# A change to a kernel

A Trainium2 kernel in Tile for eight cores. Each change is traced through the code before it is run; then its result is given, and at the end why.

## The inputs

From the reference program:

~~~python
D_MODEL = 1024
BATCH = 1
SEQ = 1024
DEPTH = 2
SSD_HEAD_DIM = 64
SSD_WIDTH = D_MODEL
SSD_HEADS = SSD_WIDTH // SSD_HEAD_DIM
SSD_GROUPS = 4
SSD_STATE = 128
SSD_CONV = 4
SSD_CHUNK = 128
SSD_CONV_CH = SSD_WIDTH + 2 * SSD_GROUPS * SSD_STATE
DA_QK_DIM = 64
DA_V_DIM = 128
DA_HEADS = D_MODEL // DA_V_DIM
DA_QK_WIDTH = DA_HEADS * 2 * DA_QK_DIM
DA_WIDTH = DA_HEADS * DA_V_DIM
Q_BLOCK = 128
REL_BUCKETS = 32
REL_MAX_DIST = 128
EVEN_SPLITS = (SSD_WIDTH, SSD_CONV_CH, SSD_HEADS, DA_QK_WIDTH, DA_QK_WIDTH, DA_WIDTH, DA_WIDTH)
EVEN_IN = sum(EVEN_SPLITS)
EVEN_MIX = SSD_WIDTH + DA_WIDTH
HG_HEAD_DIM = 128
HG_WIDTH = 2 * D_MODEL
HG_HEADS = HG_WIDTH // HG_HEAD_DIM
HG_CHUNK = 16
ODD_IN = 4 * HG_WIDTH
N_EVEN = (DEPTH + 1) // 2
N_ODD = DEPTH // 2
EPS = 1e-6
kernel_name = "ssd_diffattn_hgrn2_hybrid"
_first_inputs = setup_float32
_narrow_inputs = setup_float32
~~~

The reference program's inputs, by name, type and shape, before any split over the cores:

~~~text
x: bfloat16 [1, 1024, 1024]
norm_w: bfloat16 [2, 1024]
final_norm_w: bfloat16 [1024]
rel_bias: bfloat16 [32, 8]
even_w_in: bfloat16 [1, 1024, 7184]
even_w_out: bfloat16 [1, 2048, 1024]
conv_w: bfloat16 [1, 4, 2048]
conv_b: bfloat16 [1, 2048]
dt_bias: bfloat16 [1, 16]
A_log: bfloat16 [1, 16]
D_skip: bfloat16 [1, 16]
ssd_norm_w: bfloat16 [1, 1024]
lambda_q1: bfloat16 [1, 64]
lambda_k1: bfloat16 [1, 64]
lambda_q2: bfloat16 [1, 64]
lambda_k2: bfloat16 [1, 64]
subln_w: bfloat16 [1, 128]
odd_w_in: bfloat16 [1, 1024, 8192]
odd_w_out: bfloat16 [1, 2048, 1024]
hgrn_lower_bounds: bfloat16 [2, 2048]
hgrn_norm_w: bfloat16 [1, 128]
~~~

## The kernel

This version passes the check below. Parts that the changes do not touch are left out, as marked.

~~~python
import math
import ml_dtypes
import numpy as np
import concourse.bass as bass
from concourse import mybir
BF = mybir.dt.bfloat16
F32 = mybir.dt.float32
ALU = mybir.AluOpType
AF = mybir.ActivationFunctionType
AX = mybir.AxisListType
ALL = [list(range(8))]
MESH = ("core_a", "core_b", "hbm")
NEG = -1.0e30
EPS = 1e-6
def input_shard_spec():
    return {
        "rel_bias": (None, MESH),
        "dt_bias": (None, MESH),
        "A_log": (None, MESH),
        "D_skip": (None, MESH),
        "hgrn_lower_bounds": (None, MESH),
    }
def _bucket(n):
    if n < 16:
        return n
    v = 16 + int(np.float32(np.log(np.float32(n) / np.float32(16))) / np.float32(math.log(8)) * np.float32(16))
    return min(v, 31)
def _constants():
    p = np.arange(128)
    ident = np.eye(128)
# ... lines 31 to 37 left out
    cb = np.concatenate([ident, anti, tri, neg, np.tile(att, (1, 8)), keep], axis=1)
# ... lines 39 to 47 left out
def kernel(tc, ins, outs):
    nc = tc.nc
    V, S, G, T = nc.vector, nc.scalar, nc.gpsimd, nc.tensor
# ... lines 51 to 61 left out
    with st:
        cp = st.enter_context(tc.sbuf_pool(name="cp", bufs=1))
        pp = st.enter_context(tc.psum_pool(name="pp", bufs=1))
        dp = st.enter_context(tc.tile_pool(name="dp", bufs=1, space=bass.MemoryType.DRAM))
        def psA(dt=F32, n=1024):
            return pp.tile([128, n], dt, name="psA", tag="A", bufs=2)
        def psB(dt=F32, n=512):
            return pp.tile([128, n], dt, name="psB", tag="B", bufs=4)
        pid = sync.partition_id()
        grp = nc.s_assert_within(pid >> 1, 0, 3, skip_runtime_bounds_check_because="partition_id is in range(8)")
        cb = cp.tile([128, 1536], BF, name="cb")
        ident, anti, tri, neg = (cb[:, i * 128:(i + 1) * 128] for i in range(4))
# ... lines 74 to 76 left out
        p0 = lp.enter_context(tc.sbuf_pool(name="p0", bufs=1))
        xt = [p0.tile([128, 1024], BF, name="xt%d" % i, tag="xt%d" % i) for i in range(8)]
        W = {n: p0.tile([128, 8, 130 if n == "v" else 128], BF, name="w" + n, tag="w" + n) for n in "qkvgzxbc"}
        S.preload_act_table_set("natural_log_exp_and_others")
        rows = cp.tile([16, 128], BF, name="rows")
        rows2 = cp.tile([32, 128], BF, name="rows2")
        V.memset(rows2[:], 0.0)
        cst = cp.tile([128, 4], F32, name="cst")
        V.memset(cst[:, 0:1], EPS)
        V.memset(cst[:, 1:2], 1.0)
        eps_c, one_c = cst[:, 0:1], cst[:, 1:2]
        onesb = cp.tile([128, 128], BF, name="onesb")
# ... lines 89 to 95 left out
        def ldw(n, off):
            sync.dma_start(out=W[n][:, :, 0:128], in_=w_in[:, :, bass.ds(off, 128)])
# ... lines 98 to 114 left out
        tab = cp.tile([33, 1], BF, name="tab")
        V.memset(tab[32:33, :], 1.0)
        sync.dma_start(out=tab[0:32, :], in_=ins["rel_bias"])
        oh = cp.tile([33, 384], BF, name="oh")
        sync.dma_start(out=oh[:], in_=oh_d[:, :])
        sync.dma_start(out=cb[:, 128:512], in_=cb_d[:, 128:512])
        hv = cp.tile([128, 3, 2], BF, name="hv")
# ... lines 122 to 125 left out
        lamv = cp.tile([128, 4, 64], BF, name="lamv")
# ... lines 127 to 130 left out
        fw = cp.tile([128, 1024], BF, name="fw")
        xo = cp.tile([128, 1024], BF, name="xo")
        sync.dma_start(out=xo[:], in_=x[0, bass.ds(pid * 128, 128), :])
        wo = cp.tile([128, 16, 1024], BF, name="wo", tag="wo")
# ... lines 135 to 137 left out
        w2 = cp.tile([128, 8, 4, 256], BF, name="w2")
        for sct in (1, 2, 0, 3):
# ... lines 140 to 142 left out
        att = [cp.tile([128, 8, 128], BF, name="att%d" % h) for h in range(2)]
        kz = [cp.tile([128, 8, 2, 128], BF, name="kz%d" % h) for h in range(2)]
        qz = [cp.tile([128, 1024], BF, name="qz%d" % h) for h in range(2)]
        raw = {n: p0.tile([128, 1027], BF, name="raw" + n) for n in "xbc"}
# ... lines 147 to 152 left out
        cols = cp.tile([128, 48], F32, name="cols")
# ... lines 154 to 160 left out
        uT = p0.tile([128, 8, 1024], BF, name="uT")
        def hs(hh):
            return slice(hh * 512, (hh + 1) * 512)
        rstd = p0.tile([128, 3, 8], F32, name="rstd")
        rhl = p0.tile([128, 2, 8], BF, name="rhl")
        Rb = p0.tile([128, 1024], F32, name="Rb")
        def xstat(hh):
            for j in range(hh * 4, hh * 4 + 4):
                junk = p0.tile([128, 1024], BF, name="junk", tag="junk", bufs=2)
                if j % 4 == 3:
                    S.activation(junk[:], xt[j][:], AF.Square, accum_out=rstd[:, 0, j:j + 1])
                else:
                    V.scalar_tensor_tensor(junk[:], xt[j][:], 1.0, xt[j][:], ALU.mult, ALU.mult,
                                           accum_out=rstd[:, 0, j:j + 1])
        def xrstd(hh):
            sl = slice(hh * 4, hh * 4 + 4)
            S.activation(rstd[:, 1, sl], rstd[:, 0, sl], AF.Ln, scale=1.0 / 1024, bias=eps_c)
            S.activation(rstd[:, 2, sl], rstd[:, 1, sl], AF.Exp, scale=-0.5)
            V.tensor_copy(rhl[:, 0, sl], rstd[:, 2, sl])
            V.tensor_tensor(rhl[:, 1, sl], rstd[:, 2, sl], rhl[:, 0, sl], ALU.subtract)
        def xbcast(hh):
            ps = psB()
            for j in range(4):
                for e in range(2):
                    T.matmul(ps[:, j * 128:(j + 1) * 128], lhsT=rhl[:, e, hh * 4 + j:hh * 4 + j + 1].to_broadcast([128, 128]),
                             rhs=ident, start=(e == 0), stop=(e == 1))
            V.tensor_copy(Rb[:, hs(hh)], ps[:])
        def xtrans(hh):
            for k in range(8):
                tp = psB(BF, 512)
                for j in range(4):
                    T.transpose(tp[:, j * 128:(j + 1) * 128], xt[hh * 4 + j][:, k * 128:(k + 1) * 128], ident)
                dst = uT[:, k, hh * 512:(hh + 1) * 512]
                if k % 4 == 3:
                    V.tensor_scalar(dst, tp[:], n0(k), None, ALU.mult)
                else:
                    S.activation(dst, tp[:], AF.Copy, scale=n0(k))
        def proj(w, hh, evac):
            ps = psB()
            for k in range(8):
                T.matmul(ps[:], lhsT=w[:, k, 0:128], rhs=uT[:, k, hs(hh)], start=(k == 0), stop=(k == 7))
            evac(ps)
        qT = p0.tile([128, 1024], BF, name="qT")
        kT = p0.tile([128, 1024], BF, name="kT")
        vt = p0.tile([128, 8, 128], BF, name="vt")
        dtr = p0.tile([128, 8, 2], F32, name="dtr")
        def projv(i):
            ps = psB()
            pv = ps[:, 0:260].rearrange("p (a b) -> p a b", b=130)
            for j in range(2):
                for k in range(8):
                    T.matmul(pv[:, j, :], lhsT=uT[:, k, (2 * i + j) * 128:(2 * i + j + 1) * 128], rhs=W["v"][:, k, :],
                             start=(k == 0), stop=(k == 7))
            for j in range(2):
                rc = rstd[:, 2, 2 * i + j:2 * i + j + 1]
                S.activation(vt[:, 2 * i + j, :], pv[:, j, 0:128], AF.Copy, scale=rc)
                V.scalar_tensor_tensor(dtr[:, 2 * i + j, :], pv[:, j, 128:130], rc, hv[:, 0, :], ALU.mult, ALU.add)
        def evq(hh):
            return lambda ps: V.scalar_tensor_tensor(qT[:, hs(hh)], ps[:], 0.125, Rb[:, hs(hh)], ALU.mult, ALU.mult)
        def evk(hh):
            return lambda ps: V.tensor_tensor(kT[:, hs(hh)], ps[:], Rb[:, hs(hh)], ALU.mult)
        nlam = cp.tile([128, 1], F32, name="nlam")
        hank = cp.tile([128, 256], BF, name="hank")
        fl = lambda t: t[:].rearrange("p a b -> p (a b)")
        oT = p0.tile([128, 1024], BF, name="oT")
        yb = cp.tile([128, 8, 128], BF, name="yb")
        gr = p0.tile([128, 1024], BF, name="gr")
        zr = p0.tile([128, 1024], BF, name="zr")
        sw8 = p0.tile([128, 1], F32, name="sw8")
        def attn_scores(i):
            n = (i + 1) * 128
            nm = p0.tile([128, 8], F32, name="nm", tag="nm", bufs=3)
            Ps = []
            pss = [psA(), psA()]
            for b0 in range(0, n, 512):
                b1 = min(b0 + 512, n)
                segs = [j for j in (i - 1, i) if j >= 0 and b0 <= j * 128 < b1]
                for c in range(2):
                    cs_ = slice(c * 64, c * 64 + 64)
                    T.matmul(pss[c][:, b0:b1], lhsT=qT[cs_, i * 128:(i + 1) * 128], rhs=kT[cs_, b0:b1],
                             start=True, stop=(not segs))
                for c in range(2):
                    for j in segs:
                        hc = (j - i + 1) * 128
                        T.matmul(pss[c][:, j * 128:(j + 1) * 128], lhsT=anti, rhs=hank[:, hc:hc + 128],
                                 start=False, stop=(j == segs[-1]))
            for c in range(2):
                V.tensor_reduce(nm[:, c:c + 1], pss[c][:, 0:n], axis=AX.X, op=ALU.max, negate=True)
                P = p0.tile([128, 1024], BF, name="P", tag="P", bufs=4)
                S.activation(P[:, 0:n], pss[c][:, 0:n], AF.Exp, bias=nm[:, c:c + 1], accum_out=nm[:, 2 + c:3 + c])
                Ps.append(P)
            return nm, Ps
        def attn_finish(i, nm, Ps):
            V.reciprocal(nm[:, 4:6], nm[:, 2:4])
            d0 = p0.tile([128, 128], BF, name="d0", tag="d0", bufs=2)
            d1 = p0.tile([128, 128], BF, name="d1", tag="d1", bufs=2)
            V.tensor_scalar(d0[:], ident, nm[:, 4:5], None, ALU.mult)
            V.tensor_scalar(d1[:], ident, nm[:, 5:6], nlam[:], ALU.mult, ALU.mult)
            wT = p0.tile([128, 8, 128], BF, name="wT", tag="wT", bufs=2)
            for j0 in range(0, i + 1, 4):
                j1 = min(j0 + 4, i + 1)
                ps = psB()
                for j in range(j0, j1):
                    o_ = ps[:, (j - j0) * 128:(j - j0 + 1) * 128]
                    T.matmul(o_, lhsT=Ps[0][:, j * 128:(j + 1) * 128], rhs=d0[:], start=True, stop=False)
                    T.matmul(o_, lhsT=Ps[1][:, j * 128:(j + 1) * 128], rhs=d1[:], start=False, stop=True)
                dst = wT[:, j0:j1, :].rearrange("p a b -> p (a b)")
                if j0 == 0:
                    V.tensor_copy(dst, ps[:, 0:(j1 - j0) * 128])
                else:
                    S.activation(dst, ps[:, 0:(j1 - j0) * 128], AF.Copy)
                yield 0.12 * (j1 - j0)
            po = psB()
            for j in range(i + 1):
                T.matmul(po[:, 0:128], lhsT=vt[:, j, :], rhs=wT[:, j, :], start=(j == 0), stop=(j == i))
            V.tensor_copy(oT[:, i * 128:(i + 1) * 128], po[:, 0:128])
            yield 0.06 * (i + 1)
        def attn_norm(hh):
            osq = p0.tile([128, 512], BF, name="osq", tag="osq", bufs=2)
            S.activation(osq[:], oT[:, hs(hh)], AF.Square)
            ssp = psB()
            T.matmul(ssp[:], lhsT=onesb[:], rhs=osq[:], start=True, stop=True)
            lnv = p0.tile([128, 512], F32, name="lnv", tag="lnv", bufs=2)
            S.activation(lnv[:], ssp[:], AF.Ln, scale=1.0 / 128, bias=eps_c)
            rs = p0.tile([128, 512], BF, name="rs", tag="rs", bufs=2)
            S.activation(rs[:], lnv[:], AF.Exp, scale=-0.5)
            V.tensor_tensor(rs[:], rs[:], gr[:, hs(hh)], ALU.mult)
            V.scalar_tensor_tensor(fl(yb)[:, hs(hh)], oT[:, hs(hh)], sw8[:], rs[:], ALU.mult, ALU.mult)
        def gen_attn():
            pend = None
            for i in range(7, -1, -1):
                r = attn_scores(i)
                yield 0.12 * (i + 1) + 0.25
                if pend is not None:
                    yield from attn_finish(*pend)
                pend = (i,) + r
            yield from attn_finish(*pend)
        dts = p0.tile([128, 8, 2], F32, name="dts")
        tmp = p0.tile([128, 8, 2], F32, name="tmp")
        aex = p0.tile([128, 2], F32, name="aex")
        av = p0.tile([128, 8, 2], F32, name="av")
        ahi = p0.tile([128, 8, 2], BF, name="ahi")
        alo = p0.tile([128, 8, 2], BF, name="alo")
        csl = p0.tile([128, 2, 16], F32, name="csl")
        ncs = p0.tile([128, 8, 2], F32, name="ncs")
        dst_ = p0.tile([128, 16], F32, name="dst_")
        dtd = p0.tile([128, 16], F32, name="dtd")
        gex = p0.tile([128, 8, 2], F32, name="gex")
        grep = p0.tile([128, 2, 64, 8], F32, name="grep")
        ya = cp.tile([128, 8, 128], BF, name="ya")
        ra = cp.tile([128, 8, 128], BF, name="ra")
        rb = cp.tile([128, 8, 128], BF, name="rb")
        def a2a(src, dst):
            with tc.collective(replica_groups=ALL, shared_outs=[dst[:]], sems=1) as cc:
                (r,) = cc.sems
                inc = cc.remote_dma_broadcast_einops(dst[:], src[:], remote_sem=r, rearrange="R P S F -> S P R F")
                cc.wait_inc(r, inc, acquire=[dst[:]])
        L = [p0.tile([128, 1024], BF, name="L%d" % h, tag="xt%d" % h) for h in range(2)]
        E = [p0.tile([128, 1024], BF, name="E%d" % h, tag="xt%d" % (2 + h)) for h in range(2)]
        def evr(n, hh):
            d_ = raw[n][:, 3 + hh * 512:3 + (hh + 1) * 512]
            return lambda ps: V.tensor_tensor(d_, ps[:], Rb[:, hs(hh)], ALU.mult)
        def silu_exp(t, hh):
            tt = t[:, hs(hh)]
            e = p0.tile([128, 512], F32, name="se", tag="se", bufs=2)
            V.tensor_scalar(e[:], tt, -1.0, 80.0, ALU.mult, ALU.min)
            S.activation(e[:], e[:], AF.Exp)
            S.activation(e[:], e[:], AF.Ln, bias=one_c)
            sg = p0.tile([128, 512], BF, name="sg", tag="sgt", bufs=2)
            S.activation(sg[:], e[:], AF.Exp, scale=-1.0)
            V.tensor_tensor(tt, tt, sg[:], ALU.mult)
        dgs = []
        def mkdg():
            for ti in range(3):
                dg = p0.tile([128, 4, 128], BF, name="dg%d" % ti)
                for k in range(4):
                    V.tensor_scalar(dg[:, k, :], ident, cw(ti, k), None, ALU.mult)
                dgs.append(dg)
        cv = {n: p0.tile([128, 1024], BF, name="cv" + n, tag="xt%d" % (4 + i)) for i, n in enumerate("xbc")}
        def conv(n, hh):
            ti = "xbc".index(n)
            ps = psB()
            for k in range(4):
                T.matmul(ps[:], lhsT=dgs[ti][:, k, :], rhs=raw[n][:, hh * 512 + k:hh * 512 + k + 512],
                         start=(k == 0), stop=(k == 3))
            S.activation(cv[n][:, hs(hh)], ps[:], AF.Silu, bias=cbias(ti))
        xsT, bT, cT = cv["x"], cv["b"], cv["c"]
        X = p0.tile([128, 16, 64], BF, name="X", tag="wb")
        Xd = p0.tile([128, 16, 64], BF, name="Xd", tag="wx")
        bt = p0.tile([128, 8, 128], BF, name="bt", tag="wc")
        def gen_qk():
            for hh in range(2):
                proj(W["q"], hh, evq(hh))
                yield 2.1
                proj(W["k"], hh, evk(hh))
                yield 2.1
        def gen_ssd1():
            V.scalar_tensor_tensor(tmp[:], dtr[:], -1.0, dtr[:], ALU.mult, ALU.min)
            S.activation(tmp[:], tmp[:], AF.Exp)
            S.activation(tmp[:], tmp[:], AF.Ln, bias=one_c)
            V.scalar_tensor_tensor(dts[:], dtr[:], 0.0, tmp[:], ALU.max, ALU.add)
            S.activation(aex[:], hv[:, 1, :], AF.Exp)
            V.scalar_tensor_tensor(av[:], dts[:], -1.0, aex[:].unsqueeze(1).to_broadcast([128, 8, 2]),
                                   ALU.mult, ALU.mult)
            V.tensor_copy(ahi[:], av[:])
            V.tensor_tensor(alo[:], av[:], ahi[:], ALU.subtract)
            yield 0.1
            csp = psB()
            T.matmul(csp[:, 0:16], lhsT=tri, rhs=fl(ahi), start=True, stop=False)
            T.matmul(csp[:, 0:16], lhsT=tri, rhs=fl(alo), start=False, stop=True)
            T.matmul(csp[:, 16:32], lhsT=onesb[:], rhs=fl(ahi), start=True, stop=False)
            T.matmul(csp[:, 16:32], lhsT=onesb[:], rhs=fl(alo), start=False, stop=True)
            V.tensor_copy(csl[:].rearrange("p a b -> p (a b)"), csp[:, 0:32])
            V.tensor_scalar(ncs[:].rearrange("p a b -> p (a b)"), csl[:, 0, :], -1.0, None, ALU.mult)
            V.tensor_tensor(dst_[:], csl[:, 1, :], csl[:, 0, :], ALU.subtract)
            S.activation(dst_[:], dst_[:], AF.Exp)
            V.tensor_tensor(dtd[:], dst_[:], fl(dts), ALU.mult)
            S.activation(fl(gex), csl[:, 1, :], AF.Exp)
            V.memset(gex[:, 0, :], 0.0)
            for h in range(2):
                G.tensor_copy(grep[:, h, :, :], gex[:, :, h].unsqueeze(1).to_broadcast([128, 64, 8]))
            yield 0.3
            for h in range(2):
                for hh in range(2):
                    ps = psB()
                    T.matmul(ps[:].rearrange("p (a b) -> p a b", b=128), lhsT=ident,
                             rhs=neg.unsqueeze(1).to_broadcast([128, 4, 128]), start=True, stop=False)
                    for j in range(4):
                        c = hh * 4 + j
                        o_ = ps[:, j * 128:(j + 1) * 128]
                        T.matmul(o_, lhsT=ahi[:, c, h:h + 1].to_broadcast([128, 128]), rhs=tri, start=False, stop=False)
                        T.matmul(o_, lhsT=alo[:, c, h:h + 1].to_broadcast([128, 128]), rhs=tri, start=False,
                                 stop=(j == 3))
                    for j in range(4):
                        c = hh * 4 + j
                        S.activation(L[h][:, c * 128:(c + 1) * 128], ps[:, j * 128:(j + 1) * 128], AF.Exp,
                                     bias=ncs[:, c, h:h + 1])
                    yield 0.8
            for h in range(2):
                for hh in range(2):
                    ps = psB()
                    for j in range(4):
                        c = hh * 4 + j
                        o_ = ps[:, j * 128:(j + 1) * 128]
                        T.matmul(o_, lhsT=ahi[:, c, h:h + 1].to_broadcast([128, 128]), rhs=tri, start=True, stop=False)
                        T.matmul(o_, lhsT=alo[:, c, h:h + 1].to_broadcast([128, 128]), rhs=tri, start=False, stop=True)
                    S.activation(E[h][:, hs(hh)], ps[:], AF.Exp)
                    yield 0.6
            tx = psB(BF, 1024)
            for c in range(8):
                T.transpose(tx[:, c * 128:(c + 1) * 128], xsT[:, c * 128:(c + 1) * 128], ident)
            txv = tx[:].rearrange("p (a b) -> p a b", b=64)
            V.tensor_tensor(Xd[:], txv, dtd[:].unsqueeze(2).to_broadcast([128, 16, 64]), ALU.mult)
            V.tensor_tensor(X[:], txv, fl(dts).unsqueeze(2).to_broadcast([128, 16, 64]), ALU.mult)
            yield 0.5
            tb = psB(BF, 1024)
            for c in range(8):
                T.transpose(tb[:, c * 128:(c + 1) * 128], bT[:, c * 128:(c + 1) * 128], ident)
            S.activation(bt[:].rearrange("p a b -> p (a b)"), tb[:], AF.Copy)
            yield 0.5
            for hh in range(2):
                cbp = psB()
                for j in range(4):
                    c = hh * 4 + j
                    cs_ = slice(c * 128, (c + 1) * 128)
                    T.matmul(cbp[:, j * 128:(j + 1) * 128], lhsT=bT[:, cs_], rhs=cT[:, cs_], start=True, stop=True)
                for h in range(2):
                    V.tensor_tensor(L[h][:, hs(hh)], cbp[:], L[h][:, hs(hh)], ALU.mult)
                yield 0.3
            for h in range(2):
                G.tensor_tensor(E[h][:, 128:1024], cT[:, 128:1024], E[h][:, 128:1024], ALU.mult)
        hp = []
        def gen_ssd2():
            for k in range(8):
                G.tensor_scalar(w2[:, k, :, :], w2[:, k, :, :], n1(k), 0.0, ALU.mult, ALU.add)
            prev = p0.tile([128, 128, 8], BF, name="prev", tag="wk")
# ... lines 437 to 445 left out
            dd = p0.tile([128, 128], BF, name="dd")
            dcol = p0.tile([128, 1], F32, name="dcol")
# ... lines 448 to 454 left out
            for hh in range(2):
# ... lines 456 to 462 left out
                for j in range(4):
                    c = hh * 4 + j
                    cs_ = slice(c * 128, (c + 1) * 128)
                    for h in range(2):
                        if c > 0:
                            T.matmul(yps[h * 64:h * 64 + 64, j * 128:(j + 1) * 128], lhsT=prev[:, h * 64:h * 64 + 64, c - 1],
                                     rhs=E[h][:, cs_], start=False, stop=False)
                T.matmul(yps[:], lhsT=dd[:], rhs=xsT[:, hs(hh)], start=False, stop=True)
                V.tensor_tensor(fl(ya)[:, hs(hh)], yps[:], zr[:, hs(hh)], ALU.mult)
                yield 1.6
            a2a(ya, ra)
            for hh in range(2):
                proj(W["g"], hh, lambda ps, hh=hh: V.tensor_tensor(gr[:, hs(hh)], ps[:], Rb[:, hs(hh)], ALU.mult))
                yield 2.1
                silu_exp(gr, hh)
            hp.extend([psB(), psB()])
            for d in range(8):
                T.matmul(hp[d // 4][:, d % 4 * 128:(d % 4 + 1) * 128], lhsT=xo[:, d * 128:(d + 1) * 128], rhs=ident,
                         start=(d % 4 == 0), stop=False, skip_group_check=True)
            asq = p0.tile([128, 8, 128], BF, name="asq", tag="xt7")
            V.tensor_tensor(asq[:], ra[:], ra[:], ALU.mult)
            sp1 = psB()
            for k in range(8):
                T.matmul(sp1[:, 0:128], lhsT=onesb[:], rhs=asq[:, k, :], start=(k == 0), stop=(k == 7))
            lr = p0.tile([128, 128], F32, name="lr")
            S.activation(lr[:], sp1[:, 0:128], AF.Ln, scale=1.0 / 1024, bias=eps_c)
            rr = p0.tile([128, 128], BF, name="rr")
            S.activation(rr[:], lr[:], AF.Exp, scale=-0.5)
            V.tensor_tensor(ra[:], ra[:], rr[:].unsqueeze(1).to_broadcast([128, 8, 128]), ALU.mult)
            yield 1.0
            for d in range(8):
# ... lines 494 to 497 left out
                yield 0.55
        def interleave(a, b, ta, tb):
            da = db = 0.0
            la, lb = True, True
            while la or lb:
                if la and (not lb or da / ta <= db / tb):
                    try:
                        da += next(a)
                    except StopIteration:
                        la = False
                else:
                    try:
                        db += next(b)
                    except StopIteration:
                        lb = False
# ... lines 513 to 527 left out
        tps2 = psB(BF, 128)
        T.transpose(tps2[:, 0:32], rows2[:, :], ident[0:32, 0:32])
        V.tensor_copy(cols[:, 16:48], tps2[:, 0:32])
        mkdg()
# ... lines 532 to 535 left out
        conv("b", 0)
        proj(W["c"], 1, evr("c", 1))
        conv("c", 0)
        conv("x", 1)
        conv("b", 1)
        conv("c", 1)
        S.preload_act_table_set("natural_log_exp_and_others")
        bps = psB()
        T.matmul(bps[0:1, 0:384], lhsT=tab[:, :], rhs=oh[:, :], start=True, stop=True)
        vb = cp.tile([1, 384], BF, name="vb")
        V.tensor_copy(vb[:], bps[0:1, 0:384])
        vd = dp.tile([1, 384], BF, name="vd")
        G.dma_start(out=vd[:, :], in_=vb[:])
        vda = vd[:, :]
        hsrc = bass.AP(tensor=vda.tensor, offset=vda.offset, ap=[[1, 128], [1, 256]])
        G.dma_start(out=hank[:], in_=hsrc)
        for i in range(4):
            projv(i)
        for k in range(8):
            G.tensor_scalar(wo[:, k, :], wo[:, k, :], sn(k), 0.0, ALU.mult, ALU.add)
        lm = cp.tile([128, 2, 64], F32, name="lm")
        V.tensor_tensor(lm[:], lamv[:, 0::2, :], lamv[:, 1::2, :], ALU.mult)
        ls = cp.tile([128, 4], F32, name="ls")
        V.reduce_sum(ls[:, 0:2], lm[:], axis=AX.X)
        S.activation(ls[:, 2:4], ls[:, 0:2], AF.Exp)
        V.scalar_tensor_tensor(nlam[:], ls[:, 3:4], -0.2, ls[:, 2:3], ALU.add, ALU.subtract)
        V.tensor_scalar(sw8[:], subw, 0.8, None, ALU.mult)
        interleave(gen_qk(), gen_ssd1(), 8.4, 7.0)
        interleave(gen_attn(), gen_ssd2(), 13.0, 22.0)
        attn_norm(1)
        attn_norm(0)
        a2a(yb, rb)
        lp.close()
        p1 = st.enter_context(tc.sbuf_pool(name="p1", bufs=1, reuse_waits="tile"))
        hT = cp.tile([128, 8, 128], BF, name="hT")
        hsq = p1.tile([128, 8, 128], BF, name="hsq")
        for d in range(8):
            o_ = hp[d // 4][:, d % 4 * 128:(d % 4 + 1) * 128]
            for k in range(8):
                T.matmul(o_, lhsT=wo[:, 8 + k, d * 128:(d + 1) * 128], rhs=rb[:, k, :], start=False, stop=(k == 7),
                         skip_group_check=True)
            if d % 4 == 3:
                hh = d // 4
# ... lines 579 to 583 left out
        lr2 = p1.tile([128, 128], F32, name="lr2")
        S.activation(lr2[:], sp2[:, 0:128], AF.Ln, scale=1.0 / 1024, bias=eps_c)
        r2 = p1.tile([128, 128], F32, name="r2")
        S.activation(r2[:], lr2[:], AF.Exp, scale=-0.5)
        us = p1.tile([128, 8, 128], BF, name="us")
# ... lines 589 to 591 left out
        uN = [p1.tile([128, 8, 2, 128], BF, name="uN%d" % i) for i in range(4)]
        with tc.collective(replica_groups=ALL, shared_outs=[u[:] for u in uN], sems=4) as cc:
# ... lines 594 to 598 left out
            for i in range(4):
                cc.wait_inc(cc.sems[i], incs[i], acquire=[uN[i][:]])
        def u2(k, hh):
            return uN[k // 2][:, hh * 4:(hh + 1) * 4, k % 2, :]
        S.preload_act_table_set("silu_and_others")
        cc2 = p1.tile([128, 10], F32, name="cc2")
# ... lines 605 to 609 left out
        th = [p1.tile([128, 1024], F32, name="th%d" % h) for h in range(2)]
        sq_ = [p1.tile([128, 1024], BF, name="sq%d" % h) for h in range(2)]
        sg_ = [p1.tile([128, 1024], BF, name="sg%d" % h) for h in range(2)]
        vt2 = p1.tile([128, 8, 256], BF, name="vt2")
        def proj2(sct, h, hh, evac):
            ps = psB()
            for k in range(8):
                T.matmul(ps[:].rearrange("p (a b) -> p a b", b=128), lhsT=w2[:, k, sct, h * 128:(h + 1) * 128],
                         rhs=u2(k, hh), start=(k == 0), stop=(k == 7))
            evac(ps)
        fpsl = [(h, hh, psB()) for h in range(2) for hh in range(2)]
        for k2 in range(4):
            for h, hh, ps in fpsl:
                for k in (2 * k2, 2 * k2 + 1):
                    T.matmul(ps[:].rearrange("p (a b) -> p a b", b=128), lhsT=w2[:, k, 1, h * 128:(h + 1) * 128],
                             rhs=u2(k, hh), start=(k == 0), stop=(k == 7))
        for h, hh, ps in fpsl:
            S.activation(th[h][:, hs(hh)], ps[:], AF.Tanh, scale=0.5)
        wo2 = cp.tile([128, 16, 1024], BF, name="wo2", tag="wo")
        wo2_src = ins["odd_w_out"][0].rearrange("(k p) c -> p k c", p=128)
        for i in range(4):
            nc.scalar.dma_start(out=wo2[:, i * 4:(i + 1) * 4, :], in_=wo2_src[:, i * 4:(i + 1) * 4, :])
        S.preload_act_table_set("natural_log_exp_and_others")
        ch = lambda t: t[:].rearrange("p (a b) -> p a b", b=64)
        kk, b_, g_, d_, eq, ek, kt, R, grp2, qt, rs2, o2, yo, ro = ([None, None] for _ in range(14))
        def gate_a(h):
            kk[h] = p1.tile([128, 1024], BF, name="kk%d" % h, tag="kk%d" % h)
            V.tensor_scalar(kk[h][:], th[h][:], cc2[:, 6 + h:7 + h], cc2[:, 4 + h:5 + h], ALU.mult, ALU.add)
            b_[h] = p1.tile([128, 1024], F32, name="b%d" % h)
            for hh in range(2):
                S.activation(th[h][:, hs(hh)], th[h][:, hs(hh)], AF.Ln, scale=cc2[:, 4 + h:5 + h], bias=cc2[:, 8 + h:9 + h])
                V.tensor_tensor_scan(b_[h][:, hs(hh)], keepm, th[h][:, hs(hh)], 0.0, ALU.mult, ALU.add)
        def gate_b(h):
            bm = ch(b_[h])[:, :, 31:32]
            bl = ch(b_[h])[:, :, 63:64]
            d_[h] = p1.tile([128, 1024], F32, name="d%d" % h)
            ek[h] = p1.tile([128, 1024], BF, name="ek%d" % h, tag="ek%d" % h)
            eq[h] = p1.tile([128, 1024], BF, name="eq%d" % h, tag="eq%d" % h)
            kt[h] = p1.tile([128, 1024], BF, name="kt%d" % h)
            g_[h] = p1.tile([128, 16], F32, name="g%d" % h)
            V.memset(g_[h][:, 15:16], 0.0)
            gt = p1.tile([128, 15, 1], F32, name="gt%d" % h)
            for hh in range(2):
                sl = slice(hh * 8, hh * 8 + 8)
                V.tensor_tensor(ch(d_[h])[:, sl, :], ch(b_[h])[:, sl, :], bm[:, sl, :].to_broadcast([128, 8, 64]), ALU.subtract)
                V.tensor_scalar(d_[h][:, hs(hh)], d_[h][:, hs(hh)], 80.0, -80.0, ALU.min, ALU.max)
                S.activation(ek[h][:, hs(hh)], d_[h][:, hs(hh)], AF.Exp, scale=-1.0)
                V.tensor_tensor(kt[h][:, hs(hh)], kk[h][:, hs(hh)], ek[h][:, hs(hh)], ALU.mult)
            V.tensor_tensor(gt[:], bl[:, 0:15, :], bm[:, 0:15, :], ALU.subtract)
            V.tensor_tensor(gt[:], gt[:], bm[:, 1:16, :], ALU.add)
            S.activation(g_[h][:, 0:15], gt[:].rearrange("p a b -> p (a b)"), AF.Exp)
            grp2[h] = p1.tile([128, 32, 16], F32, name="grp2%d" % h)
            G.tensor_copy(grp2[h][:], g_[h][:].unsqueeze(1).to_broadcast([128, 32, 16]))
            S.activation(eq[h][:], d_[h][:], AF.Exp)
        def trk(h):
            ktp = psB(BF, 1024)
            for c in range(8):
                T.transpose(ktp[:, c * 128:(c + 1) * 128], kt[h][:, c * 128:(c + 1) * 128], ident)
            ktv = ktp[:].rearrange("p (a b) -> p a b", b=128)
            V.tensor_copy(kz[h][0:64, :, 0, :], ktv[0:64])
            V.tensor_copy(kz[h][64:128, :, 1, :], ktv[64:128])
        def states(h, vqs):
            if R[h] is None:
                R[h] = p1.tile([128, 128, 16], BF, name="R%d" % h)
            for vq in vqs:
                ps = psB()
                psv = ps[:].rearrange("p (v c) -> p v c", c=16)
                for c in range(16):
                    T.matmul(psv[:, :, c], lhsT=kz[h][:, c // 2, c % 2, :],
                             rhs=vt2[:, c // 2, h * 128 + vq * 32:h * 128 + vq * 32 + 32], start=True, stop=True)
                V.tensor_tensor_scan(
                    R[h][:, vq * 32:vq * 32 + 32, :].rearrange("p v c -> p (v c)"), ps[:],
                    grp2[h][:].rearrange("p v c -> p (v c)"), 0.0, ALU.add, ALU.mult)
        def qside(h):
            qt[h] = p1.tile([128, 1024], BF, name="qt%d" % h)
            V.tensor_tensor(qt[h][:], sq_[h][:], eq[h][:], ALU.mult)
            V.tensor_copy(ch(qz[h])[:, :, 32:64], ch(qt[h])[:, :, 32:64])
        def attm_(h):
            ap_ = psB()
            for c in range(16):
                b0 = c * 64
                for s in range(2):
                    po = (c % 2) * 64 + s * 32
                    T.matmul(ap_[po:po + 32, (c // 2) * 64:(c // 2) * 64 + 64],
                             lhsT=kt[h][:, b0 + s * 32:b0 + s * 32 + 32],
                             rhs=(qt[h] if s == 0 else qz[h])[:, b0:b0 + 64], start=True, stop=True)
            apv = ap_[:].rearrange("p (a b) -> p a b", b=64)
            V.tensor_tensor(att[h][0:64, :, 0:64], apv[0:64], attm[0:64], ALU.mult)
            V.tensor_tensor(att[h][64:128, :, 64:128], apv[64:128], attm[64:128], ALU.mult)
        ops = [None, None]
        def outm(h):
            ops[h] = psA()
            for j in range(8):
                T.matmul(ops[h][:, j * 128:(j + 1) * 128], lhsT=vt2[:, j, h * 128:(h + 1) * 128], rhs=att[h][:, j, :],
                         start=True, stop=False)
                for c in (2 * j, 2 * j + 1):
                    if c > 0:
                        T.matmul(ops[h][:, c * 64:(c + 1) * 64], lhsT=R[h][:, :, c - 1], rhs=qt[h][:, c * 64:(c + 1) * 64],
                                 start=False, stop=(c % 2 == 1))
            o2[h] = p1.tile([128, 1024], BF, name="o2%d" % h, tag="ek%d" % h)
        def onorm(h):
            yo[h] = cp.tile([128, 8, 128], BF, name="yo%d" % h)
            rs2[h] = p1.tile([128, 1024], BF, name="rs2%d" % h, tag="kk%d" % h)
            for hh in range(2):
                ps = psB()
                T.matmul(ps[:], lhsT=onesb[:], rhs=o2[h][:, hs(hh)], start=True, stop=True)
                S.activation(d_[h][:, hs(hh)], ps[:], AF.Ln, scale=1.0 / 128, bias=eps_c)
                S.activation(rs2[h][:, hs(hh)], d_[h][:, hs(hh)], AF.Exp, scale=-0.5)
                V.tensor_tensor(rs2[h][:, hs(hh)], rs2[h][:, hs(hh)], sg_[h][:, hs(hh)], ALU.mult)
                V.scalar_tensor_tensor(fl(yo[h])[:, hs(hh)], ops[h][:, hs(hh)], hnw, rs2[h][:, hs(hh)], ALU.mult, ALU.mult)
            ro[h] = cp.tile([128, 8, 128], BF, name="ro%d" % h)
            a2a(yo[h], ro[h])
        def projv2(i):
            ps = psB()
            for j in range(2):
                for k in range(8):
                    T.matmul(ps[:, j * 256:(j + 1) * 256], lhsT=uN[k // 2][:, 2 * i + j, k % 2, :], rhs=w2[:, k, 2, :],
                             start=(k == 0), stop=(k == 7))
            S.activation(vt2[:, 2 * i:2 * i + 2, :].rearrange("p a b -> p (a b)"), ps[:], AF.Copy)
        gate_a(0)
        projv2(0)
# ... lines 731 to 736 left out
        S.preload_act_table_set("silu_and_others")
        def evs(t, hh):
            return lambda ps: S.activation(t[:, hs(hh)], ps[:], AF.Silu)
        def evg(t, hh):
            def f(ps):
                tt = t[:, hs(hh)]
                V.tensor_copy(tt, ps[:])
                e = p1.tile([128, 512], F32, name="se", tag="se", bufs=2)
                V.tensor_scalar(e[:], tt, -1.0, 80.0, ALU.mult, ALU.min)
                S.activation(e[:], e[:], AF.Exp)
                S.activation(e[:], e[:], AF.Ln, bias=one_c)
                sg = p1.tile([128, 512], BF, name="sg", tag="sgt", bufs=2)
                S.activation(sg[:], e[:], AF.Exp, scale=-1.0)
                V.tensor_tensor(tt, tt, sg[:], ALU.mult)
            return f
        proj2(0, 0, 0, evs(sq_[0], 0))
        proj2(0, 0, 1, evs(sq_[0], 1))
        qside(0)
        trk(0)
        proj2(0, 1, 0, evs(sq_[1], 0))
        states(0, (0, 1))
        proj2(0, 1, 1, evs(sq_[1], 1))
        qside(1)
        states(0, (2, 3))
        attm_(0)
        trk(1)
        S.preload_act_table_set("natural_log_exp_and_others")
        proj2(3, 0, 0, evg(sg_[0], 0))
        proj2(3, 0, 1, evg(sg_[0], 1))
        outm(0)
        S.activation(o2[0][:], ops[0][:], AF.Square)
        attm_(1)
        states(1, (0, 1))
        proj2(3, 1, 0, evg(sg_[1], 0))
        states(1, (2, 3))
        proj2(3, 1, 1, evg(sg_[1], 1))
        onorm(0)
        outm(1)
        S.activation(o2[1][:], ops[1][:], AF.Square)
        onorm(1)
        fps = psA()
        for hh in range(2):
            for d in range(4):
                T.matmul(fps[:, hh * 512 + d * 128:hh * 512 + (d + 1) * 128], lhsT=hT[:, hh * 4 + d, :], rhs=ident,
                         start=(d == 0), stop=False, skip_group_check=True)
        for h in range(2):
            for hh in range(2):
# ... lines 784 to 786 left out
        fj = p1.tile([128, 1024], BF, name="fj", tag="eq0")
        fs = p1.tile([128, 5], F32, name="fs")
        for hh in range(2):
# ... lines 790 to 793 left out
        fin = cp.tile([128, 1024], BF, name="fin")
# ... lines 795 to 797 left out
        res = [p1.tile([128, 8, 256], BF, name="res%d" % i) for i in range(4)]
# ... lines 799 to 808 left out
~~~

## The check

Each version is built for the chip and then run in the instruction-level simulator with its race detector on. The run must end, and the outputs must be finite and agree with the reference within bounds. A version can fail by a data race, a semaphore race, a deadlock, NaN or inf, wrong values, a read of memory that it has not written, or a refusal by the build. The simulator fills memory that was never written with NaN and refuses most reads of bytes that still belong to an earlier tile. Tile gives a tile its slot at its first write; tiles of one tag take their slots in the order in which the code first writes them, while other ready work may be reordered; a deadlock over slots is found when the kernel is built. The race detector takes semaphore waits and drains, with what follows from them, as order. Queue order serves between TensorE's matmuls and transposes, except in the row-tile case below; on another engine it does not order a compute instruction's write after an earlier compute instruction's read, whatever the distance. It also counts as data races, when nothing orders them, two engines on one PSUM bank and 32-partition quadrant, reads included; two matmuls from different row tiles of one tiling mode into one bank and quadrant; and two Pool instructions in which different Q7 cores both read or both write the same 16 partitions, the cores being counted from each operand's start partition. A wait on an engine's compute instruction covers its earlier compute instructions. Most reads of SBUF or PSUM bytes last written under another tensor's name are refused, padding included.

## Change 1, to the kernel above

~~~diff
--- before.py
+++ after.py
@@ -229,9 +229,14 @@
         sw8 = p0.tile([128, 1], F32, name="sw8")
         def attn_scores(i):
             n = (i + 1) * 128
-            nm = p0.tile([128, 8], F32, name="nm", tag="nm", bufs=3)
-            Ps = []
-            pss = [psA(), psA()]
+            nm = p0.tile([128, 8], F32, name="nm", tag="nm", bufs=4)
+            if n <= 512:
+                pa, Pt = psA(), p0.tile([128, 1024], BF, name="P", tag="P", bufs=4)
+                pss = [pa[:, c * 512:c * 512 + 512] for c in range(2)]
+                Ps = [Pt[:, c * 512:c * 512 + 512] for c in range(2)]
+            else:
+                pss = [psA()[:] for c in range(2)]
+                Ps = [p0.tile([128, 1024], BF, name="P", tag="P", bufs=4)[:] for c in range(2)]
             for b0 in range(0, n, 512):
                 b1 = min(b0 + 512, n)
                 segs = [j for j in (i - 1, i) if j >= 0 and b0 <= j * 128 < b1]
@@ -246,14 +251,12 @@
                                  start=False, stop=(j == segs[-1]))
             for c in range(2):
                 V.tensor_reduce(nm[:, c:c + 1], pss[c][:, 0:n], axis=AX.X, op=ALU.max, negate=True)
-                P = p0.tile([128, 1024], BF, name="P", tag="P", bufs=4)
-                S.activation(P[:, 0:n], pss[c][:, 0:n], AF.Exp, bias=nm[:, c:c + 1], accum_out=nm[:, 2 + c:3 + c])
-                Ps.append(P)
+                S.activation(Ps[c][:, 0:n], pss[c][:, 0:n], AF.Exp, bias=nm[:, c:c + 1], accum_out=nm[:, 2 + c:3 + c])
             return nm, Ps
         def attn_finish(i, nm, Ps):
             V.reciprocal(nm[:, 4:6], nm[:, 2:4])
-            d0 = p0.tile([128, 128], BF, name="d0", tag="d0", bufs=2)
-            d1 = p0.tile([128, 128], BF, name="d1", tag="d1", bufs=2)
+            d0 = p0.tile([128, 128], BF, name="d0", tag="d0", bufs=3)
+            d1 = p0.tile([128, 128], BF, name="d1", tag="d1", bufs=3)
             V.tensor_scalar(d0[:], ident, nm[:, 4:5], None, ALU.mult)
             V.tensor_scalar(d1[:], ident, nm[:, 5:6], nlam[:], ALU.mult, ALU.mult)
             wT = p0.tile([128, 8, 128], BF, name="wT", tag="wT", bufs=2)
@@ -265,36 +268,43 @@
                     T.matmul(o_, lhsT=Ps[0][:, j * 128:(j + 1) * 128], rhs=d0[:], start=True, stop=False)
                     T.matmul(o_, lhsT=Ps[1][:, j * 128:(j + 1) * 128], rhs=d1[:], start=False, stop=True)
                 dst = wT[:, j0:j1, :].rearrange("p a b -> p (a b)")
-                if j0 == 0:
+                if j0 == 0 and i >= 4:
                     V.tensor_copy(dst, ps[:, 0:(j1 - j0) * 128])
                 else:
                     S.activation(dst, ps[:, 0:(j1 - j0) * 128], AF.Copy)
-                yield 0.12 * (j1 - j0)
+                yield 0.14 * (j1 - j0)
             po = psB()
             for j in range(i + 1):
                 T.matmul(po[:, 0:128], lhsT=vt[:, j, :], rhs=wT[:, j, :], start=(j == 0), stop=(j == i))
-            V.tensor_copy(oT[:, i * 128:(i + 1) * 128], po[:, 0:128])
-            yield 0.06 * (i + 1)
-        def attn_norm(hh):
+            S.activation(oT[:, i * 128:(i + 1) * 128], po[:, 0:128], AF.Copy)
+            yield 0.07 * (i + 1)
+        rs = p0.tile([128, 1024], BF, name="rs")
+        def attn_rstd(a, b):
             osq = p0.tile([128, 512], BF, name="osq", tag="osq", bufs=2)
-            S.activation(osq[:], oT[:, hs(hh)], AF.Square)
+            V.tensor_tensor(osq[:, 0:b - a], oT[:, a:b], oT[:, a:b], ALU.mult)
             ssp = psB()
-            T.matmul(ssp[:], lhsT=onesb[:], rhs=osq[:], start=True, stop=True)
+            T.matmul(ssp[:, 0:b - a], lhsT=onesb[:], rhs=osq[:, 0:b - a], start=True, stop=True)
             lnv = p0.tile([128, 512], F32, name="lnv", tag="lnv", bufs=2)
-            S.activation(lnv[:], ssp[:], AF.Ln, scale=1.0 / 128, bias=eps_c)
-            rs = p0.tile([128, 512], BF, name="rs", tag="rs", bufs=2)
-            S.activation(rs[:], lnv[:], AF.Exp, scale=-0.5)
-            V.tensor_tensor(rs[:], rs[:], gr[:, hs(hh)], ALU.mult)
-            V.scalar_tensor_tensor(fl(yb)[:, hs(hh)], oT[:, hs(hh)], sw8[:], rs[:], ALU.mult, ALU.mult)
+            S.activation(lnv[:, 0:b - a], ssp[:, 0:b - a], AF.Ln, scale=1.0 / 128, bias=eps_c)
+            S.activation(rs[:, a:b], lnv[:, 0:b - a], AF.Exp, scale=-0.5)
+        def attn_gate(a, b):
+            V.tensor_tensor(rs[:, a:b], rs[:, a:b], gr[:, a:b], ALU.mult)
+            V.scalar_tensor_tensor(fl(yb)[:, a:b], oT[:, a:b], sw8[:], rs[:, a:b], ALU.mult, ALU.mult)
         def gen_attn():
-            pend = None
+            pend = []
             for i in range(7, -1, -1):
-                r = attn_scores(i)
+                pend.append((i,) + attn_scores(i))
                 yield 0.12 * (i + 1) + 0.25
-                if pend is not None:
-                    yield from attn_finish(*pend)
-                pend = (i,) + r
-            yield from attn_finish(*pend)
+                if len(pend) > (1 if i >= 3 else 2):
+                    yield from attn_finish(*pend.pop(0))
+                if i == 2:
+                    attn_rstd(512, 1024)
+            yield from attn_finish(*pend.pop(0))
+            yield from attn_finish(*pend.pop(0))
+            attn_rstd(128, 512)
+            if pend:
+                yield from attn_finish(*pend.pop(0))
+            attn_rstd(0, 128)
         dts = p0.tile([128, 8, 2], F32, name="dts")
         tmp = p0.tile([128, 8, 2], F32, name="tmp")
         aex = p0.tile([128, 2], F32, name="aex")
@@ -323,7 +333,7 @@
         def silu_exp(t, hh):
             tt = t[:, hs(hh)]
             e = p0.tile([128, 512], F32, name="se", tag="se", bufs=2)
-            V.tensor_scalar(e[:], tt, -1.0, 80.0, ALU.mult, ALU.min)
+            G.tensor_scalar(e[:], tt, -1.0, 80.0, ALU.mult, ALU.min)
             S.activation(e[:], e[:], AF.Exp)
             S.activation(e[:], e[:], AF.Ln, bias=one_c)
             sg = p0.tile([128, 512], BF, name="sg", tag="sgt", bufs=2)
@@ -351,9 +361,9 @@
         def gen_qk():
             for hh in range(2):
                 proj(W["q"], hh, evq(hh))
-                yield 2.1
+                yield (0.0 if hh == 0 else 2.1)
                 proj(W["k"], hh, evk(hh))
-                yield 2.1
+                yield (0.0 if hh == 0 else 2.1)
         def gen_ssd1():
             V.scalar_tensor_tensor(tmp[:], dtr[:], -1.0, dtr[:], ALU.mult, ALU.min)
             S.activation(tmp[:], tmp[:], AF.Exp)
@@ -365,6 +375,18 @@
             V.tensor_copy(ahi[:], av[:])
             V.tensor_tensor(alo[:], av[:], ahi[:], ALU.subtract)
             yield 0.1
+            tx = psB(BF, 1024)
+            for c in range(8):
+                T.transpose(tx[:, c * 128:(c + 1) * 128], xsT[:, c * 128:(c + 1) * 128], ident)
+            txv = tx[:].rearrange("p (a b) -> p a b", b=64)
+            V.tensor_tensor(Xd[:], txv, dtd[:].unsqueeze(2).to_broadcast([128, 16, 64]), ALU.mult)
+            V.tensor_tensor(X[:], txv, fl(dts).unsqueeze(2).to_broadcast([128, 16, 64]), ALU.mult)
+            yield 0.5
+            tb = psB(BF, 1024)
+            for c in range(8):
+                T.transpose(tb[:, c * 128:(c + 1) * 128], bT[:, c * 128:(c + 1) * 128], ident)
+            S.activation(bt[:].rearrange("p a b -> p (a b)"), tb[:], AF.Copy)
+            yield 0.5
             csp = psB()
             T.matmul(csp[:, 0:16], lhsT=tri, rhs=fl(ahi), start=True, stop=False)
             T.matmul(csp[:, 0:16], lhsT=tri, rhs=fl(alo), start=False, stop=True)
@@ -406,18 +428,6 @@
                         T.matmul(o_, lhsT=alo[:, c, h:h + 1].to_broadcast([128, 128]), rhs=tri, start=False, stop=True)
                     S.activation(E[h][:, hs(hh)], ps[:], AF.Exp)
                     yield 0.6
-            tx = psB(BF, 1024)
-            for c in range(8):
-                T.transpose(tx[:, c * 128:(c + 1) * 128], xsT[:, c * 128:(c + 1) * 128], ident)
-            txv = tx[:].rearrange("p (a b) -> p a b", b=64)
-            V.tensor_tensor(Xd[:], txv, dtd[:].unsqueeze(2).to_broadcast([128, 16, 64]), ALU.mult)
-            V.tensor_tensor(X[:], txv, fl(dts).unsqueeze(2).to_broadcast([128, 16, 64]), ALU.mult)
-            yield 0.5
-            tb = psB(BF, 1024)
-            for c in range(8):
-                T.transpose(tb[:, c * 128:(c + 1) * 128], bT[:, c * 128:(c + 1) * 128], ident)
-            S.activation(bt[:].rearrange("p a b -> p (a b)"), tb[:], AF.Copy)
-            yield 0.5
             for hh in range(2):
                 cbp = psB()
                 for j in range(4):
@@ -475,6 +485,7 @@
                 proj(W["g"], hh, lambda ps, hh=hh: V.tensor_tensor(gr[:, hs(hh)], ps[:], Rb[:, hs(hh)], ALU.mult))
                 yield 2.1
                 silu_exp(gr, hh)
+            yield 3.0
             hp.extend([psB(), psB()])
             for d in range(8):
                 T.matmul(hp[d // 4][:, d % 4 * 128:(d % 4 + 1) * 128], lhsT=xo[:, d * 128:(d + 1) * 128], rhs=ident,
@@ -536,6 +547,8 @@
         conv("b", 0)
         proj(W["c"], 1, evr("c", 1))
         conv("c", 0)
+        for i in range(4):
+            projv(i)
         conv("x", 1)
         conv("b", 1)
         conv("c", 1)
@@ -549,8 +562,6 @@
         vda = vd[:, :]
         hsrc = bass.AP(tensor=vda.tensor, offset=vda.offset, ap=[[1, 128], [1, 256]])
         G.dma_start(out=hank[:], in_=hsrc)
-        for i in range(4):
-            projv(i)
         for k in range(8):
             G.tensor_scalar(wo[:, k, :], wo[:, k, :], sn(k), 0.0, ALU.mult, ALU.add)
         lm = cp.tile([128, 2, 64], F32, name="lm")
@@ -562,8 +573,9 @@
         V.tensor_scalar(sw8[:], subw, 0.8, None, ALU.mult)
         interleave(gen_qk(), gen_ssd1(), 8.4, 7.0)
         interleave(gen_attn(), gen_ssd2(), 13.0, 22.0)
-        attn_norm(1)
-        attn_norm(0)
+        attn_gate(512, 1024)
+        attn_gate(128, 512)
+        attn_gate(0, 128)
         a2a(yb, rb)
         lp.close()
         p1 = st.enter_context(tc.sbuf_pool(name="p1", bufs=1, reuse_waits="tile"))
@@ -634,7 +646,7 @@
         kk, b_, g_, d_, eq, ek, kt, R, grp2, qt, rs2, o2, yo, ro = ([None, None] for _ in range(14))
         def gate_a(h):
             kk[h] = p1.tile([128, 1024], BF, name="kk%d" % h, tag="kk%d" % h)
-            V.tensor_scalar(kk[h][:], th[h][:], cc2[:, 6 + h:7 + h], cc2[:, 4 + h:5 + h], ALU.mult, ALU.add)
+            G.tensor_scalar(kk[h][:], th[h][:], cc2[:, 6 + h:7 + h], cc2[:, 4 + h:5 + h], ALU.mult, ALU.add)
             b_[h] = p1.tile([128, 1024], F32, name="b%d" % h)
             for hh in range(2):
                 S.activation(th[h][:, hs(hh)], th[h][:, hs(hh)], AF.Ln, scale=cc2[:, 4 + h:5 + h], bias=cc2[:, 8 + h:9 + h])
@@ -652,7 +664,7 @@
             for hh in range(2):
                 sl = slice(hh * 8, hh * 8 + 8)
                 V.tensor_tensor(ch(d_[h])[:, sl, :], ch(b_[h])[:, sl, :], bm[:, sl, :].to_broadcast([128, 8, 64]), ALU.subtract)
-                V.tensor_scalar(d_[h][:, hs(hh)], d_[h][:, hs(hh)], 80.0, -80.0, ALU.min, ALU.max)
+                G.tensor_scalar(d_[h][:, hs(hh)], d_[h][:, hs(hh)], 80.0, -80.0, ALU.min, ALU.max)
                 S.activation(ek[h][:, hs(hh)], d_[h][:, hs(hh)], AF.Exp, scale=-1.0)
                 V.tensor_tensor(kt[h][:, hs(hh)], kk[h][:, hs(hh)], ek[h][:, hs(hh)], ALU.mult)
             V.tensor_tensor(gt[:], bl[:, 0:15, :], bm[:, 0:15, :], ALU.subtract)
@@ -683,7 +695,7 @@
         def qside(h):
             qt[h] = p1.tile([128, 1024], BF, name="qt%d" % h)
             V.tensor_tensor(qt[h][:], sq_[h][:], eq[h][:], ALU.mult)
-            V.tensor_copy(ch(qz[h])[:, :, 32:64], ch(qt[h])[:, :, 32:64])
+            G.tensor_copy(ch(qz[h])[:, :, 32:64], ch(qt[h])[:, :, 32:64])
         def attm_(h):
             ap_ = psB()
             for c in range(16):
@@ -737,39 +749,29 @@
         S.preload_act_table_set("silu_and_others")
         def evs(t, hh):
             return lambda ps: S.activation(t[:, hs(hh)], ps[:], AF.Silu)
-        def evg(t, hh):
-            def f(ps):
-                tt = t[:, hs(hh)]
-                V.tensor_copy(tt, ps[:])
-                e = p1.tile([128, 512], F32, name="se", tag="se", bufs=2)
-                V.tensor_scalar(e[:], tt, -1.0, 80.0, ALU.mult, ALU.min)
-                S.activation(e[:], e[:], AF.Exp)
-                S.activation(e[:], e[:], AF.Ln, bias=one_c)
-                sg = p1.tile([128, 512], BF, name="sg", tag="sgt", bufs=2)
-                S.activation(sg[:], e[:], AF.Exp, scale=-1.0)
-                V.tensor_tensor(tt, tt, sg[:], ALU.mult)
-            return f
-        proj2(0, 0, 0, evs(sq_[0], 0))
-        proj2(0, 0, 1, evs(sq_[0], 1))
+        def proj2a(sct, h, t):
+            ps = psA()
+            for hh in range(2):
+                for k in range(8):
+                    T.matmul(ps[:, hs(hh)].rearrange("p (a b) -> p a b", b=128), lhsT=w2[:, k, sct, h * 128:(h + 1) * 128],
+                             rhs=u2(k, hh), start=(k == 0), stop=(k == 7))
+                S.activation(t[:, hs(hh)], ps[:, hs(hh)], AF.Silu)
+        proj2a(0, 0, sq_[0])
+        trk(0)
         qside(0)
-        trk(0)
-        proj2(0, 1, 0, evs(sq_[1], 0))
-        states(0, (0, 1))
-        proj2(0, 1, 1, evs(sq_[1], 1))
+        proj2a(0, 1, sq_[1])
+        states(0, (0, 1, 2, 3))
         qside(1)
-        states(0, (2, 3))
         attm_(0)
         trk(1)
+        proj2a(3, 0, sg_[0])
+        states(1, (0, 1))
+        attm_(1)
+        proj2a(3, 1, sg_[1])
+        states(1, (2, 3))
         S.preload_act_table_set("natural_log_exp_and_others")
-        proj2(3, 0, 0, evg(sg_[0], 0))
-        proj2(3, 0, 1, evg(sg_[0], 1))
         outm(0)
         S.activation(o2[0][:], ops[0][:], AF.Square)
-        attm_(1)
-        states(1, (0, 1))
-        proj2(3, 1, 0, evg(sg_[1], 0))
-        states(1, (2, 3))
-        proj2(3, 1, 1, evg(sg_[1], 1))
         onorm(0)
         outm(1)
         S.activation(o2[1][:], ops[1][:], AF.Square)
~~~

### Trace

1. The hunks, in the diff's order.
- `attn_scores`: tag "nm" goes to 4 bufs. For n <= 512 one "A" tile and one "P" tile are split by c, with `pss` and `Ps` as slices.
- `attn_finish`: "d0"/"d1" go to 3 bufs, the evacuation of `ps` for small i and of `po` moves to ScalarE, and the yields change.
- `attn_norm` becomes `attn_rstd(a, b)` and `attn_gate(a, b)` over a new `rs` [128, 1024].
- `gen_attn`: `pend` is a list of up to three.
- `silu_exp`: the clamp goes to GpSimd.
- `gen_qk`: yields only.
- `gen_ssd1`: the blocks `tx` (writes `Xd`, `X`) and `tb` (writes `bt`) move ahead of `csp`.
- `gen_ssd2`: one more yield.
- `projv(0..3)` moves before `conv("x", 1)`.
- `attn_gate` is called three times before `a2a(yb, rb)`.
- `gate_a`, `gate_b`, `qside`: three VectorE operations go to GpSimd.
- Tail: `evg` is removed, `proj2a` on tag "A" with `Silu` is added, and the calls are reordered.

2. Packed scores. For i=3, n=512: b0=0, b1=512, segs=[2, 3]; c=0 writes bank 0 of `pa`, c=1 bank 1. Does a `start=True` of c=1 clear the bits of c=0? `pa` is 1024 fp32 = 4096 bytes, two banks of 2 KiB, and each c stays in its own. The Trainium skill's PSUM page limits the clearing to the bank with the output. For i=0, n=128, segs=[0], still one bank per c. For i=7 the code uses two tiles as before. The two c matmuls have K=64 at partitions 0 and 64, so different row tiles, but in different banks. This closes.

3. Slots of "P" and "nm" with the longer `pend`. i=7: pend [7], two P. i=6: [7,6], four P; 7 is finished. i=5: P of 7 reused; 6 finished. i=4: [5,4], 5 finished. i=3: [4,3], 4 finished. i=2: [3,2], length 2 is not above 2. i=1: [3,2,1], 3 finished. i=0: [2,1,0], 2 finished. The two pops after the loop take 1 and 0, so `if pend` is false. At most three single P tiles are pending late, against four slots; "nm" holds three of four. No cycle is seen.

4. `attn_rstd(512, 1024)` at i=2: are columns 512 to 1023 of `oT` written? They come from i=4..7, and 4 was finished during i=3. `attn_rstd(128, 512)` comes after 3, 2 and 1; `attn_rstd(0, 128)` after 0. `osq` uses 512, 384 and 128 columns, read at the same width. `attn_gate` reads `gr`, written in `gen_ssd2`, after the interleave has exhausted both generators. Every column of `yb` is written before `a2a`.

5. `silu_exp` on GpSimd: `e` and `tt` are SBUF tiles, so no PSUM operand reaches GpSimd. In `gate_a`, `th` and `cc2` are SBUF; in `gate_b`, `d_[h]` in place on the same partitions; in `qside`, `qz` and `qt` in SBUF. In each case all partitions 0 to 127 are used, so each Q7 core keeps to its own 16. Legal.

6. `gen_ssd1`, the moved block. In program order it now runs, before the first `yield 0.1`, the writes of `tmp`, `dts`, `aex`, `av`, `ahi`, `alo`. Then the moved code comes: `tx = psB(BF, 1024)`, eight transposes of `xsT`, and
`V.tensor_tensor(Xd[:], txv, dtd[:].unsqueeze(2).to_broadcast([128, 16, 64]), ALU.mult)`.
Who has written `dtd`? Its only printed write is `V.tensor_tensor(dtd[:], dst_[:], fl(dts), ALU.mult)`, and that stands in the block beginning `csp = psB()`, which is now after the second `yield 0.5`.

7. Might something else put that write first? `dtd` is `p0.tile([128, 16], F32, name="dtd")`, one buffer, no shared tag, and no loop runs `gen_ssd1` twice: `interleave(gen_qk(), gen_ssd1(), 8.4, 7.0)` makes one generator. Within a generator the order of statements is fixed; `interleave` only mixes in `gen_qk`, which writes `qT` and `kT`. `gen_attn` and `gen_ssd2` run later.
Could the scheduler move the late write ahead of the read? Dependencies are taken from the traced order, in which the read comes first; the later write becomes a write after read, so it must stay behind it. The inputs of the write make this firmer: `dst_` needs `csl`, which needs `csp`, all traced later.
The omitted lines cannot be inspected, but the value of `dtd` depends on `dst_`, whose printed producers all lie later. Thus the 16 columns of `dtd` are read with no write behind them, on every core and schedule.

8. The sibling read `X[:]` uses `fl(dts)`, written before `yield 0.1`; that one is sound. `tb` reads `bT` = `cv["b"]`, filled by `conv("b", 0)` and `conv("b", 1)`, and `tx` reads `cv["x"]`, whose second half is in `conv("x", 1)` and whose first half falls in left-out lines. Only `dtd` breaks the move.

9. `projv(0..3)` moved up: it reads `uT`, `W["v"]`, `rstd` and `hv`, and writes `vt` and `dtr`. All eight chunks of `uT` need `xtrans` of both halves; `proj(W["c"], 1, ...)` just above already reads the second half of `uT`. `xstat` and `xrstd` calls are in left-out lines, but `Rb` for half 1, read by `evr("c", 1)`, is made from `rstd` through `rhl`. Nothing is read early.

10. Tail. `proj2a` takes one "A" tile, two banks, one K group per bank, and ScalarE reads a half after its stop. Slots of "A" go sq0, sq1, sg0, sg1, outm(0), outm(1), `fps`: each earlier tile's `Silu` reader stands before its reuse. `states(0, ...)` follows `trk(0)`, `attm_(0)` follows `qside(0)`, `states(1, ...)` follows `trk(1)`, `attm_(1)` follows `qside(1)`. All four `Silu` passes precede the table switch. The growth in p0 is about 0.5 KiB per partition, and `rs` replaces two 1 KiB buffers.

11. Weighing. One fault is certain and needs no timing: `dtd` is read before its first write, with the slot itself tied to that write. It is met early in `gen_ssd1`, before any NaN from it could reach `Xd`'s consumers. A NaN further on, or a builder complaint about a tile without a slot, would be only another face of the same read. The forecast is a refused read of never-written memory.

Verdict before the run: it reads memory that it has not written, or goes out of bounds (chance of passing: 2 in 100).

### Result

The version read memory that it had not written, or went out of bounds.

~~~text
concourse.bass_interp.WorkerFailure: Worker process crashed during simulation: 1 (exit code 1), 2 (exit code 1), 3 (exit code 1), 4 (exit code 1), 5 (exit code 1), 6 (exit code 1), 7 (exit code 1), 8 (exit code 1)
Worker 1 raised RuntimeError: Attempt to read data for sbuf tensor dtd_236 (id: 70) accessed memory that's uninitialized
(The other workers' errors are in this exception's `raised`, and on stderr.)
~~~

## Trying a fix

Steps 6 and 7 found it: the message's `dtd_236` (id: 70), uninitialized on worker 1, is the `dtd` that the moved `Xd` multiply reads. The repair must put the `tx` block behind the `dtd` write; after `yield 0.3` it still precedes the `L` and `E` loops.

~~~diff
--- before.py
+++ after.py
@@ -376,11 +376,4 @@
             V.tensor_tensor(alo[:], av[:], ahi[:], ALU.subtract)
             yield 0.1
-            tx = psB(BF, 1024)
-            for c in range(8):
-                T.transpose(tx[:, c * 128:(c + 1) * 128], xsT[:, c * 128:(c + 1) * 128], ident)
-            txv = tx[:].rearrange("p (a b) -> p a b", b=64)
-            V.tensor_tensor(Xd[:], txv, dtd[:].unsqueeze(2).to_broadcast([128, 16, 64]), ALU.mult)
-            V.tensor_tensor(X[:], txv, fl(dts).unsqueeze(2).to_broadcast([128, 16, 64]), ALU.mult)
-            yield 0.5
             tb = psB(BF, 1024)
             for c in range(8):
@@ -403,4 +396,11 @@
                 G.tensor_copy(grep[:, h, :, :], gex[:, :, h].unsqueeze(1).to_broadcast([128, 64, 8]))
             yield 0.3
+            tx = psB(BF, 1024)
+            for c in range(8):
+                T.transpose(tx[:, c * 128:(c + 1) * 128], xsT[:, c * 128:(c + 1) * 128], ident)
+            txv = tx[:].rearrange("p (a b) -> p a b", b=64)
+            V.tensor_tensor(Xd[:], txv, dtd[:].unsqueeze(2).to_broadcast([128, 16, 64]), ALU.mult)
+            V.tensor_tensor(X[:], txv, fl(dts).unsqueeze(2).to_broadcast([128, 16, 64]), ALU.mult)
+            yield 0.5
             for h in range(2):
                 for hh in range(2):
~~~

The `Xd` multiply now follows the write of all 16 columns of `dtd`, and `dts` and `xsT` are complete by then. The `tb` block needs only `bT` and stays early. No tile is added, and each tile of tag "B" in `gen_ssd1` is read before the next is taken, so its four slots still turn over. The crash came before the attention and tail changes ran; a race or wrong value there could still show, but their printed order holds. Chance of passing: 86 in 100.

The patched version passed the check.

The run confirms that the read of `dtd` was the fault and that the rest of change 1 passes with it; it was not run on a chip. The patch cures, giving up the early `tx` transposes and `X` multiply. "must put the `tx` block behind" is too strong: only the `Xd` line had to. "needs only `bT`" omits `ident`. That `xsT` was complete rests on left-out lines for its first half. That attention had not run is inferred from code order. No other printed place needs mending.

## Why change 1 failed

The check supplies the rule: a VectorE read of SBUF bytes that nothing has written is refused. Before the change the `Xd` multiply stood after the `csp` block in the same generator, so the one printed write of its factor always came first in the traced order. The `X` multiply was never at risk, because `dts` is written before `yield 0.1`.

A chip would be harmed too (not run): the code makes VectorE multiply by whatever those 64 bytes per partition hold, so `Xd`, and what is computed from it, is wrong.

The trace in hindsight. Steps 6 and 7 decided it, and both hold. Recounted: `pend` holds at most three entries, four P tiles suffice, four `proj2a` calls precede the table switch, and `rs` at 2048 bytes equals the two former 1 KiB buffers. The patched version keeps the packed scores, the GpSimd moves and the new tail, so the doubts of steps 2, 3, 5 and 10 are settled for the simulator only. Step 10 speaks of `Silu` readers for every earlier "A" tile, but the `outm` tiles have none: theirs are `Square` and `onorm`, and those of `outm(0)` stand before `fps`. Steps 8 and 9 leaned in part on left-out lines, for the first half of `xsT` and for the statistics calls, and the pass agrees with them.

To carry over. When a block of a generator is moved earlier, list every tile it reads and check that, in the new order, the writes that fill the bytes it reads come first; here `dts` was ready but `dtd`, computed from `csp`, was not.
